# A change to a kernel

A Trainium2 kernel in Tile. Each change is traced through the code before it is run; then its result is given, and at the end why.

## The inputs

From the reference program:

~~~python
D_MODEL = 1024
BATCH = 1
SEQ = 512
DEPTH = 2
GRID_W = 64
CTX_LEN = 256
N_EVEN = (DEPTH + 1) // 2
N_ODD = DEPTH // 2
N_MOD = 6
D_FF = 4 * D_MODEL
HEAD_DIM = D_MODEL // 16
MLA_HEADS = 8
MLA_NOPE = HEAD_DIM
MLA_ROPE = HEAD_DIM // 2
MLA_V = HEAD_DIM
MLA_Q_LORA = 3 * D_MODEL // 8
MLA_KV_LORA = D_MODEL // 4
GQA_HEADS = 8
GQA_KV_HEADS = 2
GQA_DIM = HEAD_DIM
ATTN_PARTS = (MLA_Q_LORA, MLA_KV_LORA, MLA_ROPE,
              GQA_HEADS * GQA_DIM, GQA_KV_HEADS * GQA_DIM, GQA_KV_HEADS * GQA_DIM)
ATTN_IN = sum(ATTN_PARTS)
ATTN_SPLITS = tuple(sum(ATTN_PARTS[:i + 1]) for i in range(len(ATTN_PARTS) - 1))
MIX_WIDTH = MLA_HEADS * MLA_V + GQA_HEADS * GQA_DIM
ROPE_THETA = 10000.0
Q_BLOCK = 128
HYENA_ORDER = 2
HYENA_SHORT = 3
HYENA_BANDS = 8
HYENA_EMB = 1 + 2 * HYENA_BANDS
HYENA_FILTER_HIDDEN = 64
HYENA_FAST_DECAY = 0.3
HYENA_SLOW_DECAY = 1.5
HYENA_TARGET = 1e-2
EPS = 1e-6
kernel_name = "hybrid_mla_gqa_hyena_dit"
F32 = jnp.float32
~~~

The reference program's inputs, by name, type and shape:

~~~text
x: float32 [1, 512, 1024]
c: float32 [1, 1024]
ctx: float32 [1, 256, 1024]
c_ctx: float32 [1024]
w_mod: float32 [2, 1024, 6144]
b_mod: float32 [2, 6144]
norm1_g: float32 [2, 1024]
norm2_g: float32 [2, 1024]
mlp_w1: float32 [2, 1024, 4096]
mlp_w2: float32 [2, 4096, 1024]
a_w_in: float32 [1, 1024, 1440]
a_q_a_g: float32 [1, 384]
a_w_q_b: float32 [1, 384, 768]
a_kv_a_g: float32 [1, 256]
a_w_kv_b: float32 [1, 256, 1024]
a_q_norm_g: float32 [1, 64]
a_k_norm_g: float32 [1, 64]
a_w_out: float32 [1, 1024, 1024]
h_w_in: float32 [1, 1024, 3072]
h_conv_w: float32 [1, 3, 3072]
h_conv_b: float32 [1, 3072]
h_f_w1: float32 [1, 17, 64]
h_f_b1: float32 [1, 64]
h_f_w2: float32 [1, 64, 64]
h_f_b2: float32 [1, 64]
h_f_w3: float32 [1, 64, 64]
h_f_b3: float32 [1, 64]
h_f_freq: float32 [1, 3, 64]
h_f_w4: float32 [1, 64, 4096]
h_skip: float32 [1, 2, 1024]
h_w_out: float32 [1, 1024, 1024]
final_g: float32 [1024]
~~~

## The kernel

This version passes the check below. Parts that the changes do not touch are left out, as marked.

~~~python
import math
from contextlib import ExitStack
import numpy as np
import concourse.bass as bass
import concourse.tile as tile
from concourse import mybir
F32 = mybir.dt.float32
F32R = mybir.dt.float32r
AF = mybir.ActivationFunctionType
ALU = mybir.AluOpType
AX = mybir.AxisListType
P = 128
D, S, C, FF = 1024, 512, 256, 4096
L = S + C
KD = D // P
EPS = 1e-6
QL, KVL, RP, HD = 384, 256, 32, 64
NH = 8
SC_MLA = 1.0 / math.sqrt(96.0)
SC_GQA = 1.0 / math.sqrt(64.0)
MAGIC = 12582912.0
TWO_PI_HI = 6.28125
TWO_PI_LO = 2.0 * math.pi - TWO_PI_HI
HALVES = (slice(0, 256), slice(256, 512))
class Split:
    def __init__(self, hi, lo):
        self.hi, self.lo = hi, lo
    def __getitem__(self, key):
        return Split(self.hi[key], self.lo[key])
class Alias:
    def __init__(self, pool, names):
        self.pool, self.names = pool, names
    def tile(self, shape, dtype, name):
        slot, bufs = self.names[name]
        return self.pool.tile(shape, dtype, name=slot, bufs=bufs)
def f(ap):
    return ap.bitcast(F32)
class Kernel:
    def __init__(self, tc, a, out, dbg=None):
        self.tc, self.nc, self.a, self.out, self.dbg = tc, tc.nc, a, out, dbg or {}
        self.bg = []
    def dump(self, name, ap):
        if name in self.dbg:
            self.nc.sync.dma_start(out=self.dbg[name], in_=ap)
    def rows(self, ap):
        return ap[0].rearrange("(b p o) d -> o b p d", b=2, o=2)
    def tick(self, n=1):
        for _ in range(n):
            while self.bg:
                try:
                    next(self.bg[0])
                    break
                except StopIteration:
                    self.bg.pop(0)
    def zip_bg(self, *lists):
        qs = [list(q) for q in lists]
        while any(qs):
            for q in qs:
                while q:
                    try:
                        next(q[0])
                        break
                    except StopIteration:
                        q.pop(0)
            yield
    def drain(self):
        while self.bg:
            self.tick()
    def mm3(self, ps, w, x, first, last):
        mm = self.nc.tensor.matmul
        mm(ps, w.hi, x.hi, start=first, stop=False)
        mm(ps, w.hi, x.lo, start=False, stop=False)
        mm(ps, w.lo, x.hi, start=False, stop=last)
    def big(self):
        return self.psA.tile([P, 2, 512], F32, name="big")
    def cv(self):
        return self.psB.tile([P, 512], F32, name="cv", bufs=5)
    def sm(self):
        return self.psB.tile([P, 512], F32, name="sm")
    def split_w(self, r3, wp=None):
        nc = self.nc
        wp = wp or self.wp
        kt, n = r3.shape[1], r3.shape[2]
        hi = wp.tile([P, kt, n], F32R, name="whi")
        lo = wp.tile([P, kt, n], F32R, name="wlo")
        nc.scalar.copy(hi, r3)
        nc.vector.tensor_tensor(out=lo, in0=r3, in1=f(hi), op=ALU.subtract)
        return Split(hi, lo)
    def fetch(self, src, kt, n):
        raw = self.wp.tile([P, kt, n], F32, name="wraw")
        self.nc.sync.dma_start(out=raw, in_=src.rearrange("(k p) n -> p k n", p=P))
        return raw
    def weights(self, srcs, kt):
        raw = self.fetch(srcs[0], kt, srcs[0].shape[1])
        for i, src in enumerate(srcs):
            cur, n = raw, src.shape[1]
            if i + 1 < len(srcs):
                raw = self.fetch(srcs[i + 1], kt, srcs[i + 1].shape[1])
            yield [self.split_w(cur[:, :, m:min(m + P, n)]) for m in range(0, n, P)]
    def weight(self, src, kt, n, wps=(None, None)):
        raw = self.fetch(src, kt, n)
        return [self.split_w(raw[:, :, m:min(m + P, n)], wps[m // P]) for m in range(0, n, P)]
    def weight_heads(self, src, kt, heads, e0, en, per):
        raw = self.wp.tile([P, kt, heads, en], F32, name="wraw")
        v = src.rearrange("(k p) (h e) -> p k h e", p=P, e=per)
        for k in range(kt):
            self.nc.sync.dma_start(out=raw[:, k], in_=v[:, k, :, e0:e0 + en])
        return self.split_w(raw.rearrange("p k h e -> p k (h e)"))
    def split_to(self, dst, src, act=True, lo_eng=None):
        nc = self.nc
        if act:
            nc.scalar.copy(dst.hi, src)
        else:
            nc.vector.tensor_copy(dst.hi, src)
        (lo_eng or nc.vector).tensor_tensor(out=dst.lo, in0=src, in1=f(dst.hi), op=ALU.subtract)
    def newton(self, y, v, t, eng=None):
        V = self.nc.vector
        (eng or V).tensor_tensor(out=t, in0=y, in1=y, op=ALU.mult)
        V.scalar_tensor_tensor(out=t, in0=t, scalar=-0.5, in1=v, op0=ALU.mult, op1=ALU.mult)
        V.scalar_tensor_tensor(out=y, in0=t, scalar=1.5, in1=y, op0=ALU.add, op1=ALU.mult)
    def rsqrt_bcast(self, pool, ps, n, inv_n, tag, tmp=None):
        nc = self.nc
        y = pool.tile([P, n], F32, name=tag + "y")
        v = pool.tile([P, n], F32, name=tag + "v")
        t = pool.tile([P, n], F32, name=tmp or tag + "t")
        nc.scalar.activation(out=y, in_=ps, func=AF.Abs_reciprocal_sqrt, bias=self.epsc, scale=inv_n)
        nc.vector.tensor_scalar(out=v, in0=ps, scalar1=inv_n, scalar2=EPS, op0=ALU.mult, op1=ALU.add)
        self.newton(y, v, t)
        return y
    def constants(self):
        nc, a = self.nc, self.a
        cp = self.const
        cst = cp.tile([P, a["k_cst"].shape[1]], F32, name="cst")
# ... lines 134 to 138 left out
        self.ones = cp.tile([P, P], F32, name="ones")
        nc.vector.memset(self.ones, 1.0)
        self.epsc = cp.tile([P, 1], F32, name="epsc")
        nc.vector.memset(self.epsc, EPS)
        self.epsc2 = cp.tile([P, 1], F32, name="epsc2")
    def conditioning(self, tp):
        nc, a = self.nc, self.a
        rows = lambda ap: ap.rearrange("(n p) -> n p", p=P)
        r = tp.tile([16, P], F32, name="crow")
# ... lines 148 to 152 left out
        cc = self.const.tile([P, 16], F32, name="silu")
# ... lines 154 to 156 left out
    def vectors(self, tp):
# ... lines 158 to 160 left out
        A = tp.tile([P, P], F32, name="vA")
        B = tp.tile([P, P], F32, name="vB")
        Cv = tp.tile([32, P], F32, name="vC")
# ... lines 164 to 175 left out
        for i, nm in enumerate(("h_f_b1", "h_f_b2", "h_f_b3")):
# ... lines 177 to 182 left out
        self.Acol = cp.tile([P, P], F32, name="Acol")
        self.Bcol = cp.tile([P, P], F32, name="Bcol")
        self.Ccol = cp.tile([P, 8], F32, name="Ccol")
# ... lines 186 to 192 left out
        B_ = self.Bcol
# ... lines 194 to 201 left out
    def mod_start(self, tp):
        nc, a = self.nc, self.a
        ps = [self.sm() for _ in range(4)]
        self.xnT = tp.tile([P, KD, L], F32, name="xnT")
        xs = []
        for k in range(KD):
            w = tp.tile([P, 2048], F32, name="wm", bufs=3)
            nc.sync.dma_start(out=w, in_=a["w_mod"][0, k * P:(k + 1) * P, 0:2048])
            if 1 <= k < 7:
                xt = tp.tile([P, D], F32, name="n0x", bufs=3)
                t = k - 1
                src = self.rows(a["x"])[t // 2, t % 2] if t < 4 else a["ctx"][0, (t - 4) * P:(t - 3) * P]
                nc.sync.dma_start(out=xt, in_=src)
                xs.append(xt)
# ... lines 216 to 221 left out
    def norm0(self, tp, t, xt):
        nc = self.nc
        xn = tp.tile([P, D], F32, name="n0n", bufs=2)
        st = tp.tile([P, 4], F32, name="n0s", bufs=2)
# ... lines 226 to 231 left out
        for src, dst in ((xt, self.xT), (xn, self.xnT)):
# ... lines 233 to 238 left out
            if src is xt:
                nc.scalar.copy(o, ps)
            else:
                nc.vector.tensor_copy(o, ps)
    def mod_finish(self, tp):
        nc, ps, cp = self.nc, self.mod_ps, self.const
        rows = []
        for n in range(4):
            row = tp.tile([2, 512], F32, name=f"modrow{n}")
            if n % 2:
                nc.vector.tensor_copy(row, ps[n][0:2])
            else:
                nc.scalar.copy(row, ps[n][0:2])
            rows.append(row)
# ... lines 253 to 258 left out
        for v in range(2):
            t = cp.tile([P, 16], F32, name=f"shsc{v}")
# ... lines 261 to 263 left out
            self.shsc.append(t)
    def modulate0(self, h, v, cols):
        nc = self.nc
        for k in range(KD):
            sh, g = self.shsc[v][:, k:k + 1], self.shsc[v][:, 8 + k:9 + k]
            x = self.xnT[:, k, cols]
            nc.vector.tensor_scalar(out=x, in0=x, scalar1=g, scalar2=sh, op0=ALU.mult, op1=ALU.add)
            self.split_to(h[:, k], x)
    def mod_chunks(self, l, ms, res):
        nc, a = self.nc, self.a
        nm = len(ms)
        out = self.const.tile([P, nm, 8], F32, name=f"mod{l}_{ms[0]}")
        for i, m in enumerate(ms):
            res[m] = out[:, i]
        def gen():
            mb = self.mod_bufs
            R = self.modp.tile([P, 4, 32], F32, name="modR", bufs=1)
            for i, m in enumerate(ms):
                acc = self.modp.tile([P, 1024], F32, name="modacc", bufs=1)
                for k in range(KD):
                    w = self.modp.tile([P, 1024], F32, name="modw", bufs=mb)
                    nc.sync.dma_start(out=w, in_=a["w_mod"][l, k * P:(k + 1) * P, m * D:(m + 1) * D])
                    s = self.silu[:, k:k + 1]
                    if l == 0:
                        nc.scalar.activation(out=w if k else acc, in_=w, func=AF.Identity, scale=s)
                        if k:
                            nc.gpsimd.tensor_tensor(out=acc, in0=acc, in1=w, op=ALU.add)
                    elif k == 0:
                        nc.vector.tensor_scalar(out=acc, in0=w, scalar1=s, scalar2=None, op0=ALU.mult)
                    else:
                        nc.vector.scalar_tensor_tensor(out=acc, in0=w, scalar=s, in1=acc, op0=ALU.mult, op1=ALU.add)
                    yield
                tr = self.modp.tile([P, 1024], F32, name="modw", bufs=mb)
# ... lines 297 to 305 left out
            for i, m in enumerate(ms):
                nc.vector.tensor_tensor(out=out[:, i], in0=o[:, i], in1=self.bmod(l, m), op=ALU.add)
                if m in (1, 4):
                    self.fold_gain(out[:, i], self.n1g(l) if m == 1 else self.n2g(l))
            yield
        return gen()
    def fold_gain(self, sc, g):
        self.nc.vector.scalar_tensor_tensor(out=sc, in0=sc, scalar=1.0, in1=g, op0=ALU.add, op1=ALU.mult)
    def inv_rms(self, np_, cols):
        nc = self.nc
        n = cols.stop - cols.start
        ps = self.sm()[:, 0:n]
        acc = np_.tile([P, n], F32, name="nacc")
        for k in range(KD):
            s = acc if k == 0 else np_.tile([P, n], F32, name="nsq")
            nc.scalar.activation(out=s, in_=self.xT[:, k, cols], func=AF.Square)
            if 0 < k < KD - 1:
                nc.vector.tensor_tensor(out=acc, in0=acc, in1=s, op=ALU.add)
# ... lines 324 to 326 left out
    def normT(self, np_, h, gcol, shcol, cols):
        nc = self.nc
        R = self.inv_rms(np_, cols)
        n = cols.stop - cols.start
        for k in range(KD):
            t = np_.tile([P, n], F32, name="nxr")
            u = np_.tile([P, n], F32, name="nu")
            nc.vector.scalar_tensor_tensor(out=t, in0=self.xT[:, k, cols], scalar=gcol[:, k:k + 1], in1=R,
                                           op0=ALU.mult, op1=ALU.mult)
            nc.scalar.activation(out=h.hi[:, k, cols], in_=t, func=AF.Identity, bias=shcol[:, k:k + 1])
            if k % 2:
                nc.scalar.activation(out=u, in_=t, func=AF.Identity, bias=shcol[:, k:k + 1])
            else:
                nc.vector.tensor_scalar(out=u, in0=t, scalar1=shcol[:, k:k + 1], scalar2=None, op0=ALU.add)
            nc.vector.tensor_tensor(out=h.lo[:, k, cols], in0=u, in1=f(h.hi[:, k, cols]), op=ALU.subtract)
    def new_h(self, hp):
        return Split(hp.tile([P, KD, S], F32R, name="h_hi"), hp.tile([P, KD, S], F32R, name="h_lo"))
    def rope(self, pool, out, src, cos, sin, mask, tag):
        nc = self.nc
        sh = pool.tile(list(src.shape), F32, name=tag + "sh")
        b = pool.tile(list(src.shape), F32, name=tag + "b")
        nc.vector.stream_shuffle(sh, src, mask)
        nc.gpsimd.tensor_tensor(out=b, in0=src, in1=cos, op=ALU.mult)
        nc.vector.tensor_tensor(out=sh, in0=sh, in1=sin, op=ALU.mult)
        nc.gpsimd.tensor_tensor(out=out, in0=sh, in1=b, op=ALU.add)
    def row_scale(self, ip, tp, ps, n, scale):
        nc = self.nc
        row = tp.tile([8, S], F32, name="srow")[0:n]
# ... lines 355 to 358 left out
        y = ip.tile([P, 4 * n], F32, name=f"qry{n}")
        v, t_ = (tp.tile([P, 32], F32, name=nm)[:, 0:4 * n] for nm in ("qrv", "qrt"))
# ... lines 361 to 365 left out
    def attn_in(self, hl, hc, w0, gp, ip, tp):
        nc, a = self.nc, self.a
        w_in = a["a_w_in"][0]
        rt = tp.tile([P, 2, S], F32, name="ropet")
# ... lines 370 to 374 left out
        def block_done(fn=None):
            while later:
                later.pop(0)()
            if fn:
                later.append(fn)
            next(hidden, None)
            self.tick(3)
        def proj(ps, w, mn=P):
            for k in range(KD):
                self.mm3(ps[0:mn, 0, :], w[:, k], hl[:, k], k == 0, k == KD - 1)
            for k in range(KD):
                self.mm3(ps[0:mn, 1, 0:C], w[:, k], hc[:, k], k == 0, k == KD - 1)
# ... lines 387 to 390 left out
        for c in range(2):
            w = w0 if c == 0 else next(ws)
            if c == 0:
                p2 = [self.sm(), self.sm()]
# ... lines 395 to 397 left out
            for m in range(2):
                j = 2 * c + m
                ps = p2[m] if c == 0 else self.sm()
                for k in range(KD):
                    if c:
                        self.mm3(ps, w[m][:, k], hl[:, k], k == 0, k == KD - 1)
                s = tp.tile([P, S], F32, name="sqS")
                nc.scalar.activation(out=s, in_=ps, func=AF.Square)
                q0 = tp.tile([P, S], F32, name="gq0")
                nc.scalar.activation(out=q0, in_=ps, func=AF.Identity, scale=self.Ccol[:, 6:7])
                block_done(lambda j=j, s=s: nc.tensor.matmul(pss[0:8], self.ind[:, j, 0:8], s, start=(j == 0), stop=(j == 3)))
                q = gp.tile([P, S], F32, name=f"gq{j}")
# ... lines 410 to 416 left out
        gk = tp.tile([P, L], F32, name="prj", bufs=3)
# ... lines 418 to 420 left out
        gvT = tp.tile([P, L], F32, name="prj", bufs=3)
        nc.scalar.copy(gvT, flat(psv))
        sq = tp.tile([P, L], F32, name="sqL")
# ... lines 424 to 429 left out
        R = self.rsqrt_bcast(tp, flat(pr), L, 1.0 / HD, "r", "sqL")
# ... lines 431 to 435 left out
        for g in range(2):
            st = Split(gp.tile([P, L], F32R, name=f"gK{g}hi"), gp.tile([P, L], F32R, name=f"gK{g}lo"))
            o, x = slice(64 * g, 64 * g + 64), slice(64 - 64 * g, 128 - 64 * g)
            nc.scalar.copy(st.hi[o], gk[o])
            nc.vector.tensor_tensor(out=st.lo[o], in0=gk[o], in1=f(st.hi[o]), op=ALU.subtract)
# ... lines 441 to 443 left out
        self.gV = ip.tile([P, 6, 2, P], F32R, name="gV")
# ... lines 445 to 455 left out
        for m in range(2):
            ps = self.big()
            proj(ps, w[m])
            t = tp.tile([P, L], F32, name="prj", bufs=3)
            nc.scalar.copy(t, flat(ps))
            sq = tp.tile([P, L], F32, name="sqL")
            nc.scalar.activation(out=sq, in_=t, func=AF.Square)
            def stat(m=m, sq=sq):
                for b, n in ((0, S), (1, C)):
                    nc.tensor.matmul(prs[:, b, 0:n], self.ones, sq[:, b * S:b * S + n], start=(m == 0), stop=(m == 1))
# ... lines 466 to 471 left out
        R = self.rsqrt_bcast(tp, flat(prs), L, 1.0 / KVL, "r", "sqL")
        self.ckv = Split(ip.tile([P, 2, L], F32R, name="ckvhi"), ip.tile([P, 2, L], F32R, name="ckvlo"))
# ... lines 474 to 477 left out
        rt = tp.tile([P, 2, S], F32, name="ropet")
        nc.sync.dma_start(out=rt, in_=a["k_rope"][:, 2:4])
        kr = tp.tile([32, L], F32, name="prj", bufs=3)
        nc.scalar.copy(kr, flat(ps)[0:32])
        self.rope(tp, kr[:, 0:S], kr[:, 0:S], rt[0:32, 0], rt[0:32, 1], m8, "rp")
        self.kr = Split(ip.tile([32, L], F32R, name="krhi"), ip.tile([32, L], F32R, name="krlo"))
        self.split_to(self.kr, kr)
        psc = self.sm()
        self.cq = Split(ip.tile([P, 3, S], F32R, name="cqhi"), ip.tile([P, 3, S], F32R, name="cqlo"))
        for c, n in ((0, 256), (1, 128)):
            w = next(ws)
            for mm in range(n // P):
# ... lines 490 to 493 left out
                s = tp.tile([P, S], F32, name="sqS")
                nc.scalar.activation(out=s, in_=ps, func=AF.Square)
                block_done(lambda m=m, s=s: nc.tensor.matmul(psc[0:1], self.ind[:, 4 + m, 8:9], s, start=(m == 0), stop=(m == 2)))
                q0 = tp.tile([P, S], F32, name="gq0")
# ... lines 498 to 502 left out
    def score_tile(self, ap, score, scale_j, t):
# ... lines 504 to 507 left out
        sm = ap.tile([P, 4], F32, name="smx", bufs=12)
# ... lines 509 to 511 left out
        p = ap.tile([P, L], F32, name="prob", bufs=7)
# ... lines 513 to 516 left out
    def heads(self, ap, op, todo, last, bg=1):
        nc = self.nc
        def pair_steps(h, half, Ps, vsel):
# ... lines 520 to 523 left out
            def tr(i):
                pt = self.sm()
                for k2 in range(2):
                    for t in range(2):
                        nc.tensor.transpose(pt[:, 256 * k2 + t * P:256 * k2 + (t + 1) * P],
                                            Ps[t][:, (2 * i + k2) * P:(2 * i + k2 + 1) * P], self.ident)
                hi = ap.tile([P, S], F32R, name="pThi", bufs=3)
                lo = ap.tile([P, S], F32R, name="pTlo", bufs=3)
                self.split_to(Split(hi, lo), pt)
                pts.append((hi, lo))
            def pv(i):
                for k2 in range(2):
                    kt = 2 * i + k2
                    v = vsel(kt)
                    for x in pts[i]:
                        nc.tensor.matmul(po, v, x[:, 256 * k2:256 * k2 + 256],
                                         start=(kt == 0 and x is pts[i][0]), stop=(kt == 5 and x is pts[i][1]))
            for step in ("t0", "t1", "v0", None, "t2", "v1", "v2"):
                if step:
                    (tr if step[0] == "t" else pv)(int(step[1]))
                else:
                    yield
            if half == 1:
                r0 = 64 * (h % 2)
                if h % 2 == 0:
                    self.of = ap.tile([P, S], F32, name="ofull", bufs=2)
                of = self.of
                nc.scalar.copy(of[r0:r0 + 64], self.po[64:128])
                nc.vector.tensor_tensor(out=of[r0:r0 + 64], in0=self.po[0:64], in1=of[r0:r0 + 64], op=ALU.add)
                if h % 2 == 1:
                    O = Split(op.tile([P, S], F32R, name="Ohi"), op.tile([P, S], F32R, name="Olo"))
                    self.split_to(O, of, lo_eng=nc.gpsimd)
                    self.O[h // 2] = O
        def advance(g):
            if g is not None:
                next(g, None)
        for h, prepare in todo:
            score, sj, vsel = prepare()
            for half in range(2):
                back = self.pairs.pop(0) if len(self.pairs) >= 2 else None
                Ps = [self.score_tile(ap, score, sj, 2 * half)]
                advance(back)
# ... lines 566 to 574 left out
    def gqa(self, ap):
        nc = self.nc
        def prepare(h):
            j, h2, g = h // 2, h % 2, h // 4
            qs = ap.tile([P, S], F32R, name="qst", bufs=2)
            o, x = slice(64 * h2, 64 * h2 + 64), slice(64 - 64 * h2, 128 - 64 * h2)
            nc.scalar.copy(qs[o], self.gq[j][o])
            nc.vector.tensor_tensor(out=qs[x], in0=self.gq[j][o], in1=f(qs[o]), op=ALU.subtract)
            def score(s, t):
                q = qs[:, t * P:(t + 1) * P]
                for b, n in ((0, S), (1, C)):
                    sl = slice(b * S, b * S + n)
                    nc.tensor.matmul(s[:, b, 0:n], q, self.gK[g].hi[:, sl], start=True, stop=False)
                    nc.tensor.matmul(s[:, b, 0:n], q, self.gK[g].lo[:, sl], start=False, stop=True)
            return score, h, lambda kt: self.gV[:, kt, g]
        return [(8 + h, lambda h=h: prepare(h)) for h in range(NH)]
    def mla_values(self, mp, gp):
# ... lines 592 to 594 left out
        V = mp.tile([P, 6, NH, P], F32R, name="mV")
        self.mV, self.qr = V, []
        for t in range(6):
            ps = self.sm()
            tok = slice(t * P, (t + 1) * P)
            pso = ps.rearrange("p (h e) -> p h e", h=NH)
            n = 0
# ... lines 602 to 608 left out
        mrope = self.wp.tile([P, 4, S], F32, name="wraw")
        nc.sync.dma_start(out=mrope[:, 0:2], in_=a["k_rope"][:, 2:4])
        wr = self.weight_heads(w_q, 3, NH, 64, 32, 96)
        for g in range(2):
# ... lines 613 to 618 left out
            s = Split(mp.tile([P, S], F32R, name=f"qr{g}hi"), mp.tile([P, S], F32R, name=f"qr{g}lo"))
# ... lines 620 to 622 left out
    def mla(self, ap):
# ... lines 624 to 627 left out
        def prepare(h):
            j = h // 2
            if h % 2 == 0:
# ... lines 631 to 640 left out
                for h2 in range(2):
                    hh = h + h2
                    r = slice(64 * h2, 64 * h2 + 64)
                    K = Split(ap.tile([96, L], F32R, name="mKhi", bufs=2), ap.tile([96, L], F32R, name="mKlo", bufs=2))
                    Q = Split(ap.tile([96, S], F32R, name="mQhi", bufs=2), ap.tile([96, S], F32R, name="mQlo", bufs=2))
                    self.split_to(K[0:64], pkf[r])
                    self.split_to(Q[0:64], psq[r])
                    hr = slice(32 * (hh % 4), 32 * (hh % 4) + 32)
                    for dst, src in ((K.hi[64:96], self.kr.hi), (K.lo[64:96], self.kr.lo),
                                     (Q.hi[64:96], qr[hh // 4].hi[hr]), (Q.lo[64:96], qr[hh // 4].lo[hr])):
                        nc.sync.dma_start(out=f(dst), in_=f(src))
                    self.mkq[hh] = K, Q
            K, Q = self.mkq[h]
            def score(s, t):
                q = Q[:, t * P:(t + 1) * P]
                for b, n in ((0, S), (1, C)):
                    self.mm3(s[:, b, 0:n], q, K[:, b * S:b * S + n], True, True)
            return score, 8, lambda kt: V[:, kt, h]
        return [(h, lambda h=h: prepare(h)) for h in range(NH)]
    def add_proj(self, *args, **kw):
        for _ in self.add_proj_steps(*args, **kw):
            self.tick()
    def add_proj_steps(self, w_src, rows, gcol, rhs, cols=slice(0, S), kept=None):
        nc = self.nc
        kt = len(rows)
        n = cols.stop - cols.start
        for c in range(4):
            src = w_src[rows[0] * P:(rows[0] + kt) * P, 256 * c:256 * c + 256]
            w = kept[2 * c:2 * c + 2] if kept else [None, None]
            if not isinstance(w[0], Split):
                w = self.weight(src, kt, 256, w)
                if kept and kept[2 * c]:
                    kept[2 * c:2 * c + 2] = w
            for m in range(2):
                d = 2 * c + m
                ps = self.sm()[:, 0:n]
                for k in range(kt):
                    self.mm3(ps, w[m][:, k], rhs(k)[:, cols], k == 0, k == kt - 1)
                xt = self.xT[:, d, cols]
                nc.vector.scalar_tensor_tensor(out=xt, in0=ps, scalar=gcol[:, d:d + 1], in1=xt,
                                               op0=ALU.mult, op1=ALU.add)
                yield
    def project_norm_project(self, proj, norm, h, weights):
        A, B = HALVES
# ... lines 685 to 697 left out
    def mlp_up(self, l, h, mp, g, first=()):
        nc, a = self.nc, self.a
        H = []
        def act(ps):
            r = mp.tile([P, S], F32, name="mr", bufs=2)
            nc.scalar.activation(out=r, in_=ps, func=AF.Relu)
            s = mp.tile([P, S], F32, name="ms", bufs=2)
            nc.vector.scalar_tensor_tensor(out=s, in0=ps, scalar=0.0, in1=r, op0=ALU.max, op1=ALU.mult)
            hh = Split(mp.tile([P, S], F32R, name="mHhi", bufs=9), mp.tile([P, S], F32R, name="mHlo", bufs=9))
            self.split_to(hh, s)
            H.append(hh)
            self.tick()
# ... lines 710 to 719 left out
        return H
    def mlp_down(self, l, H, gcol, g, cols=slice(0, S), kept=None):
        self.add_proj(self.a["mlp_w2"][l], list(range(8 * g, 8 * g + 8)), gcol, lambda k: H[k], cols, kept)
    def sine(self, fp, ps, bcol, fcol):
        V = self.nc.vector
        y = fp.tile([P, L], F32, name="prj", bufs=3)[0:64, 0:S]
        t = fp.tile([P, L], F32, name="prj", bufs=3)[0:64, 0:S]
        V.tensor_scalar(out=y, in0=ps, scalar1=bcol, scalar2=fcol, op0=ALU.add, op1=ALU.mult)
        V.tensor_scalar(out=t, in0=y, scalar1=1.0 / (2.0 * math.pi), scalar2=MAGIC, op0=ALU.mult, op1=ALU.add)
        V.tensor_scalar(out=t, in0=t, scalar1=MAGIC, scalar2=None, op0=ALU.subtract)
        V.scalar_tensor_tensor(out=y, in0=t, scalar=-TWO_PI_HI, in1=y, op0=ALU.mult, op1=ALU.add)
        V.scalar_tensor_tensor(out=y, in0=t, scalar=-TWO_PI_LO, in1=y, op0=ALU.mult, op1=ALU.add)
        V.tensor_scalar(out=y, in0=y, scalar1=3.1415925, scalar2=-3.1415925, op0=ALU.min, op1=ALU.max)
        self.nc.scalar.activation(out=y, in_=y, func=AF.Sin)
        return y
    def load_tables(self, pool, names):
        nc, a = self.nc, self.a
        order = {"CET": 0, "SET": 1, "CO": 2, "SO": 3, "CE": 4, "SE": 5}
        res = {}
        for n in names:
            i = order[n]
            hi = pool.tile([P, 2, 256], F32R, name=n + "hi", bufs=1)
            lo = pool.tile([P, 2, 256], F32R, name=n + "lo", bufs=1)
            nc.gpsimd.dma_start(out=hi, in_=a["k_dft"][:, i, 0])
            nc.gpsimd.dma_start(out=lo, in_=a["k_dft"][:, i, 1])
            res[n] = Split(hi, lo)
        return res
    def filter_mlp(self, fp, cp):
        nc, a = self.nc, self.a
        ft = fp.tile([P, L], F32, name="prj", bufs=3)[0:17, 0:S]
        ws = fp.tile([P, L], F32, name="sqL")
# ... lines 751 to 762 left out
        self.h3 = cp.tile([P, S], F32R, name="h3st", bufs=1)
# ... lines 764 to 766 left out
    def filter_unit(self, fp, T, n, c, kdst):
        nc, a = self.nc, self.a
        ch = slice(256 * c, 256 * c + 256)
        wf = fp.tile([64, 2, 256], F32, name="w4raw", bufs=1)
        for dr in range(2):
            nc.sync.dma_start(out=wf[:, dr], in_=a["h_f_w4"][0][:, (dr * 2 + n) * D + 256 * c:(dr * 2 + n) * D + 256 * c + 256])
        win = fp.tile([P, 4, 256], F32, name="win", bufs=1)
        nc.sync.dma_start(out=win, in_=a["k_win"][:, :, ch])
        skip = fp.tile([P, 256], F32, name="skip")
        nc.scalar.dma_start(out=skip, in_=a["h_skip"][0, n:n + 1, ch].broadcast_to([P, 256]))
        eo, spl = [], []
        for i, op in enumerate((ALU.add, ALU.subtract)):
            ws = fp.tile([64, 256], F32, name="w4s")
            nc.vector.tensor_tensor(out=ws, in0=wf[:, 0], in1=wf[:, 1], op=op)
            w2 = Split(fp.tile([P, 256], F32R, name="w4hi"), fp.tile([P, 256], F32R, name="w4lo"))
# ... lines 782 to 785 left out
            e = fp.tile([P, 4, 256], F32, name=f"eo{i}", bufs=1)
            for t2 in range(2):
                ps = self.sm()
                for tt in range(2):
                    t = 2 * t2 + tt
                    par, blk = t // 2, t % 2
                    lhs = self.h3[:, 256 * blk + par:256 * blk + 256:2]
                    o = ps[:, 256 * tt:256 * tt + 256]
                    nc.tensor.matmul(o, lhs, w2.hi, start=True, stop=False)
                    nc.tensor.matmul(o, lhs, w2.lo, start=False, stop=True)
                nc.vector.tensor_tensor(out=e[:, 2 * t2:2 * t2 + 2], in0=ps.rearrange("p (t n) -> p t n", t=2),
                                        in1=win[:, 2 * t2:2 * t2 + 2], op=ALU.mult)
            eo.append(e)
            yield
        pn = self.sm()
        sq = fp.tile([P, 4, 256], F32, name="eohi", bufs=2)
        sq2 = fp.tile([P, 4, 256], F32, name="eolo", bufs=2)
# ... lines 803 to 808 left out
        v = fp.tile([P, 256], F32, name="fv")
        y = fp.tile([P, 256], F32, name="fy")
        t_ = fp.tile([P, 256], F32, name="ft")
# ... lines 812 to 818 left out
        for i in range(2):
            s = Split(fp.tile([P, 4, 256], F32R, name="eohi", bufs=2), fp.tile([P, 4, 256], F32R, name="eolo", bufs=2))
# ... lines 821 to 827 left out
        for i, (te, to) in enumerate((("CET", "CO"), ("SET", "SO"))):
            pe, po = self.sm(), self.sm()
            if i:
                yield
            for ps, tab, off in ((pe, T[te], 0), (po, T[to], 2)):
                for ft in range(2):
                    for tt in range(2):
                        self.mm3(ps[:, 256 * ft:256 * ft + 256], tab[:, tt, ft * P:(ft + 1) * P],
                                 spl[i][:, off + tt], tt == 0, tt == 1)
            ka = fp.tile([P, 2, 256], F32, name="ka")
            kb = fp.tile([P, 2, 256], F32, name="kb")
            v3 = lambda ap: ap.rearrange("p (t n) -> p t n", t=2)
            nc.vector.tensor_tensor(out=ka, in0=v3(pe), in1=yb, op=ALU.mult)
            nc.vector.tensor_tensor(out=kb, in0=v3(po), in1=yb, op=ALU.mult)
            if i == 0:
                nc.gpsimd.tensor_tensor(out=ka, in0=ka, in1=sb, op=ALU.add)
            K = fp.tile([P, 2, 512], F32, name="Kout")
            nc.gpsimd.tensor_tensor(out=v3(K[:, 0]), in0=ka, in1=kb, op=ALU.add)
            if i == 0:
                nc.gpsimd.tensor_tensor(out=v3(K[:, 1]), in0=ka, in1=kb, op=ALU.subtract)
            else:
                nc.gpsimd.tensor_tensor(out=v3(K[:, 1]), in0=kb, in1=ka, op=ALU.subtract)
            nc.sync.dma_start(out=kdst[:, 2 * i:2 * i + 2], in_=K)
    def hyena_conv(self, hp, T, u, K):
        nc = self.nc
        ps = {}
        for nm, off in (("CO", 2), ("CET", 0), ("SO", 2), ("SET", 0)):
            p = self.cv()
            for ft in range(2):
                for tt in range(2):
                    self.mm3(p[:, 256 * ft:256 * ft + 256], T[nm][:, tt, ft * P:(ft + 1) * P],
                             u[:, off + tt], tt == 0, tt == 1)
            ps[nm] = p
        tl = lambda n, b=1: hp.tile([P, 512], F32, name=n, bufs=b)
        V, G, A = nc.vector, nc.gpsimd, nc.scalar
        tt = lambda e, o, x, y, op: e.tensor_tensor(out=o, in0=x, in1=y, op=op)
        cb, sb = tl("fcb"), tl("fsb")
        A.copy(cb, ps["CO"])
        A.copy(sb, ps["SO"])
        Ur1, Ur2, Us1, Us2 = tl("Ur1"), tl("Ur2"), tl("Us1"), tl("Us2")
        tt(V, Ur1, ps["CET"], cb, ALU.add)
        tt(V, Ur2, ps["CET"], cb, ALU.subtract)
        tt(V, Us1, ps["SET"], sb, ALU.add)
        tt(V, Us2, sb, ps["SET"], ALU.subtract)
        Y = []
        for Ur, Us, kr, ks in ((Ur1, Us1, 0, 2), (Ur2, Us2, 1, 3)):
            Yr, t2 = tl("Yr%d" % kr), tl("ftmp", 2)
            tt(V, Yr, Ur, K[:, kr], ALU.mult)
            tt(G, t2, Us, K[:, ks], ALU.mult)
            tt(G, Ur, Ur, K[:, ks], ALU.mult)
            tt(V, Us, Us, K[:, kr], ALU.mult)
            tt(V, Yr, Yr, t2, ALU.subtract)
            tt(V, Ur, Ur, Us, ALU.add)
            Y.append((Yr, Ur))
        (Yr1, Ys1), (Yr2, Ys2) = Y
        res = {}
        for nm, x, y, op in (("CE", Yr1, Yr2, ALU.add), ("SE", Ys1, Ys2, ALU.subtract),
                             ("CO", Yr1, Yr2, ALU.subtract), ("SO", Ys1, Ys2, ALU.add)):
            t = tl("fcmb", 2)
            tt(G if nm in ("CO", "SO") else V, t, x, y, op)
            s = Split(hp.tile([P, 512], F32R, name="P%shi" % nm, bufs=1), hp.tile([P, 512], F32R, name="P%slo" % nm, bufs=1))
            self.split_to(s, t)
            res[nm] = s
        return res
    def hyena(self, h, zp, first, open_hp, kdram, gcol, finish):
        nc, a = self.nc, self.a
        w_in, w_out = a["h_w_in"][0], a["h_w_out"][0]
        Z, Y = {}, {}
        def shorts(c, nm, base, m, ps):
            ct = (base + 256 * c) // P + m
            t = zp.tile([P, S], F32, name="z" + nm, bufs=4 if nm == "x2" else 2)
            nc.scalar.activation(out=t, in_=ps, func=AF.Identity, bias=self.cb(ct), scale=self.cw(1, ct))
            for o0, i0, n, tap in ((1, 256, 255, 0), (0, 256, 256, 2), (256, 0, 256, 0), (256, 1, 255, 2)):
                nc.vector.scalar_tensor_tensor(out=t[:, o0:o0 + n], in0=ps[:, i0:i0 + n], scalar=self.cw(tap, ct),
                                               in1=t[:, o0:o0 + n], op0=ALU.mult, op1=ALU.add)
            Z[c][nm].append(t)
        def project(c, parts=(("v", 2048), ("x1", 0), ("x2", 1024))):
            z = Z.setdefault(c, {})
            for nm, base in parts:
                col = base + 256 * c
                w = self.weight(w_in[:, col:col + 256], KD, 256)
                z[nm] = []
                for m in range(2):
                    ps = self.sm()
                    for k in range(KD):
                        self.mm3(ps, w[m][:, k], h[:, k], k == 0, k == KD - 1)
                    shorts(c, nm, base, m, ps)
                    yield
        def chunk(c):
            z = Z[c]
            u = Split(hp.tile([P, 4, 256], F32R, name="uhi", bufs=1), hp.tile([P, 4, 256], F32R, name="ulo", bufs=1))
            x1 = hp.tile([P, 4, 256], F32, name="x1T", bufs=1)
            for nm in ("v", "x1"):
                for o in range(2):
                    ps = self.cv()
                    for tt in range(2):
                        for m in range(2):
                            nc.tensor.transpose(ps[:, 256 * tt + m * P:256 * tt + (m + 1) * P],
                                                z[nm][m][:, 256 * o + 128 * tt:256 * o + 128 * tt + 128], self.ident)
                    pv = ps.rearrange("p (t n) -> p t n", t=2)
                    if nm == "v":
                        self.split_to(u[:, 2 * o:2 * o + 2], pv)
                    else:
                        nc.scalar.copy(x1[:, 2 * o:2 * o + 2], pv)
            K = hp.tile([P, 4, 512], F32, name="Kin", bufs=1)
            nc.sync.dma_start(out=K, in_=kdram[0][c])
            yield 1
            Pm = self.hyena_conv(hp, T, u, K)
            yield 2
            u = Split(hp.tile([P, 4, 256], F32R, name="uhi", bufs=1), hp.tile([P, 4, 256], F32R, name="ulo", bufs=1))
            for o, tabs in ((0, ("CE", "SE")), (1, ("CO", "SO"))):
                ps = self.cv()
                for tt in range(2):
                    n = 0
                    for nm in tabs:
                        for ft in range(2):
                            self.mm3(ps[:, 256 * tt:256 * tt + 256], T[nm][:, ft, tt * P:(tt + 1) * P],
                                     Pm[nm][:, 256 * ft:256 * ft + 256], n == 0, n == 3)
                            n += 1
                t = hp.tile([P, 2, 256], F32, name="y1", bufs=2)
                nc.vector.tensor_tensor(out=t, in0=ps.rearrange("p (t n) -> p t n", t=2),
                                        in1=x1[:, 2 * o:2 * o + 2], op=ALU.mult)
                self.split_to(u[:, 2 * o:2 * o + 2], t)
            K = hp.tile([P, 4, 512], F32, name="Kin", bufs=1)
            nc.sync.dma_start(out=K, in_=kdram[1][c])
            yield 3
            Pm = self.hyena_conv(hp, T, u, K)
            yield 4
            for m in range(2):
                ps = self.cv()
                for o, tabs in ((0, ("CE", "SE")), (1, ("CO", "SO"))):
                    n = 0
                    for nm in tabs:
                        for ft in range(2):
                            self.mm3(ps[:, 256 * o:256 * o + 256], Pm[nm][:, 256 * ft + m * P:256 * ft + (m + 1) * P],
                                     T[nm][:, ft, :], n == 0, n == 3)
                            n += 1
                t = hp.tile([P, 2, 256], F32, name="y1", bufs=2)
                nc.vector.tensor_tensor(out=t, in0=ps.rearrange("p (o m) -> p o m", o=2), in1=z["x2"][m].rearrange("p (o m) -> p o m", o=2), op=ALU.mult)
                s = Split(hp.tile([P, S], F32R, name="yhi", bufs=4), hp.tile([P, S], F32R, name="ylo", bufs=4))
                self.split_to(s, t.rearrange("p o m -> p (o m)"))
                Y[2 * c + m] = s
        wo = lambda c, cols=slice(0, S), kept=None: self.add_proj_steps(
            w_out, list(range(2 * c - 2, 2 * c + 2)), gcol, lambda k: Y[2 * c - 2 + k], cols, kept)
        Z[0] = {"v": []}
        for m in range(2):
            shorts(0, "v", 2048, m, first[m])
        hp = open_hp()
        T = self.load_tables(hp, ("CET", "SET", "CO", "SO", "CE", "SE"))
        for _ in project(0, (("x1", 0), ("x2", 1024))):
            pass
        for c in range(4):
            other = project(c + 1) if c < 3 else wo(1)
            for n in chunk(c):
                for _ in range((0, 1, 2, 1, 2)[n] if c < 3 else (0, 0, 3, 1, 4)[n]):
                    next(other, None)
            for _ in other:
                pass
        kept = [Alias(p, {"whi": (hi, b), "wlo": (lo, b)}) for p, hi, lo, b in (
            (zp, "zv", "zx1", 2), (zp, "zv", "zx1", 2), (hp, "fcb", "fsb", 1), (hp, "Yr0", "Yr1", 1),
            *((hp, f"P{nm}hi", f"P{nm}lo", 1) for nm in ("CE", "SE", "CO", "SO")))]
        def last(hf):
            for _ in wo(3, hf, kept):
                pass
        return finish(last)
    def final(self, fp, hf):
        nc = self.nc
        o = hf // 256
        R = self.inv_rms(fp, slice(hf, hf + 256))
        xn = fp.tile([P, KD, 256], F32, name="fxn", bufs=1)
        for k in range(KD):
            nc.vector.scalar_tensor_tensor(out=xn[:, k], in0=self.xT[:, k, hf:hf + 256], scalar=self.fing(k), in1=R,
                                           op0=ALU.mult, op1=ALU.mult)
        for b in range(2):
            res = fp.tile([P, D], F32, name="fo")
            for h in range(2):
                ps = self.sm()
                for k4 in range(4):
                    nc.tensor.transpose(ps[:, k4 * P:(k4 + 1) * P], xn[:, 4 * h + k4, b * P:(b + 1) * P], self.ident)
                if h:
                    nc.scalar.copy(res[:, 512:1024], ps)
                else:
                    nc.vector.tensor_copy(res[:, 0:512], ps)
            nc.sync.dma_start(out=self.rows(self.out)[o, b], in_=res)
    def build(self, stage=99):
        tc, nc, a = self.tc, self.nc, self.a
        pool = tc.tile_pool
        with ExitStack() as es:
            E = es.enter_context
            self.const = E(pool(name="const", bufs=1))
            dram = E(pool(name="dram", bufs=1, space=bass.MemoryType.DRAM))
            self.wp = E(pool(name="wp", bufs=2))
            kd = [[dram.tile([P, 4, 512], F32, name=f"kd{n}_{c}") for c in range(4)] for n in range(2)]
            self.xT = E(pool(name="pers", bufs=1, side="right")).tile([P, KD, S], F32, name="xT")
            self.constants()
            self.O = {}
            ps_es = E(ExitStack())
            psum = lambda **kw: ps_es.enter_context(pool(space=bass.MemoryType.PSUM, **kw))
            self.psA = psum(name="psA", bufs=2)
            self.psB = psum(name="psB", bufs=4)
            with pool(name="hp0", bufs=1) as hp0:
                m0 = {}
                self.mod_bufs = 3
                mod_es = E(ExitStack())
                self.modp = mod_es.enter_context(pool(name="modp", bufs=1))
                self.bg = [self.mod_chunks(0, (2, 3, 4, 5), m0)]
                with pool(name="setup", bufs=1, side="right") as tp:
# ... lines 1035 to 1039 left out
                    hl, hc = (Split(hp0.tile([P, KD, n], F32R, name=nm + "_hi"), hp0.tile([P, KD, n], F32R, name=nm + "_lo"))
                              for nm, n in (("hl", S), ("hc", C)))
                    self.modulate0(hl, 0, slice(0, S))
                    self.modulate0(hc, 1, slice(S, L))
                if stage == 1:
                    self.dump("hl", f(hl.hi))
# ... lines 1046 to 1058 left out
            with pool(name="mp", bufs=1) as mp, pool(name="ap", bufs=1) as ap:
                wo = a["a_w_out"][0]
                with pool(name="gx", bufs=1) as gx:
                    self.bg = [self.mla_values(mp, gx)]
# ... lines 1063 to 1066 left out
                with pool(name="kq", bufs=1) as kq:
                    todo = self.mla(kq)
                    self.heads(ap, op, todo[:1], False)
                    self.heads(ap, op, [], False)
                    self.bg = [self.add_proj_steps(wo, (4, 5, 6, 7), m0[2], lambda k: self.O[4 + k])]
                    self.heads(ap, op, todo[1:], True, 2)
                    self.drain()
            ip_es.close()
            hp_es = E(ExitStack())
            hp = hp_es.enter_context(pool(name="hp", bufs=1, side="right"))
            np_es = E(ExitStack())
            wx = np_es.enter_context(pool(name="wx", bufs=2, side="right"))
            np_ = np_es.enter_context(pool(name="np", bufs=2, side="right"))
            kept = [np_es.enter_context(pool(name="kept", bufs=8, side="right"))] * 8
            nc.scalar.activation(out=self.epsc2, in_=self.epsc, func=AF.Abs_reciprocal_sqrt)
            ps_es.close()
            self.psB = psum(name="psC", bufs=8)
            h = self.new_h(hp)
            first = self.project_norm_project(
                lambda hf: self.add_proj(wo, (0, 1, 2, 3), m0[2], lambda k: self.O[k], hf, kept),
                lambda hf: self.normT(np_, h, m0[4], m0[3], hf), h,
                lambda: self.weight(a["mlp_w1"][0][:, 0:256], KD, 256, (wx, wx)))
            op_es.close()
# ... lines 1090 to 1094 left out
            with pool(name="mlp", bufs=1) as mp:
                with ExitStack() as bg_es:
                    for g in range(4):
                        H = self.mlp_up(0, h, mp, g, () if g else first)
                        if g == 0:
# ... lines 1100 to 1102 left out
                            T = self.load_tables(fp, ("CET", "SET", "CO", "SO"))
# ... lines 1104 to 1111 left out
                wx = np_es.enter_context(pool(name="wx2", bufs=2, side="right"))
                h = self.new_h(hp)
                with pool(name="np2", bufs=2) as np_, pool(name="kept", bufs=4) as kp:
                    kept = [kp] * 4 + [None] * 4
                    first = self.project_norm_project(
                        lambda hf: self.mlp_down(0, H, m0[5], 3, hf, kept),
                        lambda hf: self.normT(np_, h, m1[1], m1[0], hf), h,
                        lambda: self.weight(a["h_w_in"][0][:, 2048:2304], KD, 256, (wx, wx)))
            self.dump("xT", self.xT)
            if stage == 3:
                return
            hy_es = E(ExitStack())
            zp = hy_es.enter_context(pool(name="zp", bufs=1))
            hy = []
            def open_hy():
                np_es.close()
                ps_es.close()
                self.psB = psum(name="psD", bufs=3)
                hy.append(hy_es.enter_context(pool(name="hy", bufs=1)))
                return hy[0]
            def finish(proj):
                ps_es.close()
                self.psB = psum(name="psE", bufs=8)
                h = self.new_h(hp)
                np_ = Alias(hy[0], {"nacc": ("Ur1", 1), "nsq": ("ftmp", 2), "ny": ("Us1", 1), "nv": ("Us2", 1),
                                    "nt": ("Ur2", 1), "nxr": ("fcmb", 2), "nu": ("y1", 2)})
                wx = (Alias(hy[0], {"whi": ("uhi", 1), "wlo": ("ulo", 1)}),
                      Alias(hy[0], {"whi": ("x1T", 1), "wlo": ("Kin", 1)}))
                return h, self.project_norm_project(
                    proj, lambda hf: self.normT(np_, h, m1[4], m1[3], hf), h,
                    lambda: self.weight(a["mlp_w1"][1][:, 0:256], KD, 256, wx))
            h, first = self.hyena(h, zp, first, open_hy, kd, m1[2], finish)
            self.dump("xT", self.xT)
            if stage == 4:
                return
            hy_es.close()
            with pool(name="mlp", bufs=1, side="right") as mp:
                H = self.mlp_up(1, h, mp, 0, first)
                for g in range(3):
                    self.mlp_down(1, H, m1[5], g)
                    H = self.mlp_up(1, h, mp, g + 1)
                with pool(name="fin", bufs=2) as fp, pool(name="kept", bufs=6) as kp:
                    kept = [kp] * 6 + [None] * 2
                    for hf in HALVES:
                        self.mlp_down(1, H, m1[5], 3, hf, kept)
                        self.final(fp, hf.start)
def _r12(x):
    u = np.ascontiguousarray(x, np.float32).view(np.uint32).astype(np.uint64)
    u = (u + 0x7FF + ((u >> 12) & 1)) >> 12 << 12
    return u.astype(np.uint32).view(np.float32)
def _tables():
# ... lines 1163 to 1179 left out
    for i, w in enumerate((HD, RP)):
        nf = w // 4
        inv = (np.float32(10000.0) ** (-np.arange(nf, dtype=np.float32) / np.float32(nf))).astype(np.float32)
        for p in range(P):
            e = p % w
            pos = row if e < w // 2 else col
            ang = pos.astype(np.float32) * inv[e % nf]
            rope[p, 2 * i] = np.cos(ang.astype(np.float64))
            rope[p, 2 * i + 1] = np.sin(ang.astype(np.float64)) * (-1.0 if e % (w // 2) < nf else 1.0)
    t["k_rope"] = rope
    th = 2.0 * np.pi * (np.arange(256)[:, None] + 0.5) / 1024.0
# ... lines 1191 to 1209 left out
_INS = ["x", "c", "ctx", "c_ctx", "w_mod", "b_mod", "norm1_g", "norm2_g", "mlp_w1", "mlp_w2", "a_w_in",
# ... lines 1211 to 1213 left out
def kernel(**inputs):
    import concourse.bacc as _bacc
    from concourse.bass_utils import run_bass_kernel_spmd as _run
    nc = _bacc.Bacc("TRN2", target_bir_lowering=False, num_devices=1)
    arrays, aps = {}, {}
    data = {n: np.ascontiguousarray(inputs[n]) for n in _INS}
    data.update(_tables())
    for name, arr in data.items():
        arrays[f"in_{name}"] = arr
        aps[name] = nc.dram_tensor(f"in_{name}", arr.shape, mybir.dt.from_np(arr.dtype), kind="ExternalInput").ap()
    out = nc.dram_tensor("out_0", (1, S, D), F32, kind="ExternalOutput").ap()
# ... lines 1225 to 1229 left out
~~~

## The check

Each version is built for the chip and then run in the instruction-level simulator with its race detector on. The run must end, and the outputs must be finite and agree with the reference within bounds. A version can fail by a data race, a semaphore race, a deadlock, NaN or inf, wrong values, a read of memory that it has not written, or a refusal by the build. The simulator fills memory that was never written with NaN and refuses most reads of bytes that still belong to an earlier tile. Tile gives a tile its slot at its first write; tiles of one tag take their slots in the order in which the code first writes them, while other ready work may be reordered; a deadlock over slots is found when the kernel is built.

## Change 1, to the kernel above

~~~diff
--- before.py
+++ after.py
@@ -1,4 +1,5 @@
 import math
+from itertools import chain
 from contextlib import ExitStack
 import numpy as np
 import concourse.bass as bass
@@ -895,13 +896,13 @@
         Z, Y = {}, {}
         def shorts(c, nm, base, m, ps):
             ct = (base + 256 * c) // P + m
-            t = zp.tile([P, S], F32, name="z" + nm, bufs=4 if nm == "x2" else 2)
+            t = zp.tile([P, S], F32, name="z" + nm, bufs=2)
             nc.scalar.activation(out=t, in_=ps, func=AF.Identity, bias=self.cb(ct), scale=self.cw(1, ct))
             for o0, i0, n, tap in ((1, 256, 255, 0), (0, 256, 256, 2), (256, 0, 256, 0), (256, 1, 255, 2)):
                 nc.vector.scalar_tensor_tensor(out=t[:, o0:o0 + n], in0=ps[:, i0:i0 + n], scalar=self.cw(tap, ct),
                                                in1=t[:, o0:o0 + n], op0=ALU.mult, op1=ALU.add)
             Z[c][nm].append(t)
-        def project(c, parts=(("v", 2048), ("x1", 0), ("x2", 1024))):
+        def project(c, parts):
             z = Z.setdefault(c, {})
             for nm, base in parts:
                 col = base + 256 * c
@@ -967,19 +968,20 @@
                 s = Split(hp.tile([P, S], F32R, name="yhi", bufs=4), hp.tile([P, S], F32R, name="ylo", bufs=4))
                 self.split_to(s, t.rearrange("p o m -> p (o m)"))
                 Y[2 * c + m] = s
-        wo = lambda c, cols=slice(0, S), kept=None: self.add_proj_steps(
-            w_out, list(range(2 * c - 2, 2 * c + 2)), gcol, lambda k: Y[2 * c - 2 + k], cols, kept)
+        wo = lambda r0, r1, cols=slice(0, S), kept=None: self.add_proj_steps(
+            w_out, list(range(r0, r1)), gcol, lambda k: Y[r0 + k], cols, kept)
         Z[0] = {"v": []}
         for m in range(2):
             shorts(0, "v", 2048, m, first[m])
         hp = open_hp()
         T = self.load_tables(hp, ("CET", "SET", "CO", "SO", "CE", "SE"))
-        for _ in project(0, (("x1", 0), ("x2", 1024))):
+        for _ in project(0, (("x1", 0),)):
             pass
         for c in range(4):
-            other = project(c + 1) if c < 3 else wo(1)
+            other = chain(project(c, (("x2", 1024),)),
+                          project(c + 1, (("v", 2048), ("x1", 0))) if c < 3 else wo(0, 6))
             for n in chunk(c):
-                for _ in range((0, 1, 2, 1, 2)[n] if c < 3 else (0, 0, 3, 1, 4)[n]):
+                for _ in range((0, 1, 2, 1, 2)[n] if c < 3 else (0, 1, 3, 2, 4)[n]):
                     next(other, None)
             for _ in other:
                 pass
@@ -987,7 +989,7 @@
             (zp, "zv", "zx1", 2), (zp, "zv", "zx1", 2), (hp, "fcb", "fsb", 1), (hp, "Yr0", "Yr1", 1),
             *((hp, f"P{nm}hi", f"P{nm}lo", 1) for nm in ("CE", "SE", "CO", "SO")))]
         def last(hf):
-            for _ in wo(3, hf, kept):
+            for _ in wo(6, 8, hf, kept):
                 pass
         return finish(last)
     def final(self, fp, hf):
~~~

### Trace

1. The diff, hunk by hunk.
   - Import: `from itertools import chain`, a Python name only.
   - `shorts`: tag `zx2` in pool `zp` goes from 4 slots to 2. Tags `zv` and `zx1` stay at 2.
   - `project(c, parts)` loses its default.
   - `wo` takes `(r0, r1, cols, kept)` in place of `c`. It touches row blocks of `w_out`, the dictionary `Y`, tags `wraw`/`whi`/`wlo` and PSUM tag `sm`.
   - Before the loop only `x1` of chunk 0 is projected.
   - In the loop, `other` is a chain of chunk c's own `x2` and then the next chunk's `v` and `x1`, or `wo(0, 6)` at c = 3. The step counts at c = 3 become (0, 1, 3, 2, 4).
   - `last`: `wo(6, 8, hf, kept)`.

2. Python names and dictionary order. Does `chunk(0)` find its entries? `Z[0] = {"v": []}` is filled by `shorts(0, "v", ...)`, and `project(0, (("x1", 0),))` then adds `z["x1"]` through `setdefault`. `chunk(c)` reads `z["x2"][m]` only after `yield 4`. At c < 3 the counts are one step at yield 1 and two at yield 2, so both `x2` steps have run by yield 2. At c = 3 they are one and three: both `x2` steps plus two `wo` steps. For chunk 1, `v` and `x1` come from steps 3 to 6 of chunk 0's chain, and the closing `for _ in other` finishes any remainder. `chain(...)` builds generators whose bodies start at the first `next`, so building them early reads nothing. Every key exists when it is read.

3. `zx2` with two slots. Chunk 0's pair is written during chunk 0 and read after its `yield 4`. Chunk 1's pair is first written in chunk 1, after those reads in code. At most two are live, so the slots suffice, provided the reads of `z["x2"]` themselves can run. Those reads produce `t` in `y1` and depend on `cv` banks and `Pm` only. For `zv`, chunk c's pair is read by the transposes ahead of `yield 1`, and chunk c+1's `v` is written from step 3. That also fits.

4. Shapes in `wo`. `wo(0, 6)` gives `rows` = 0..5, kt = 6, source rows 0 to 767, `wraw` [128, 6, 256], and `whi`/`wlo` [128, 6, 128]. `project` already uses kt = 8 (`KD`) in the same tags, so each slot is large enough. `wo(6, 8)` gives kt = 2 and source rows 768 to 1023. Its kept weights are [128, 2, 128], 1,024 bytes per partition, in aliased slots of 2,048 bytes (`zv`, `fcb`, `Yr0`, `PCEhi`). The two calls cover rows 0..7 once each, so the sum into `xT` is complete. Operands and engines are unchanged: fp32r matmuls into `sm`, then a VectorE update with one PSUM input.

5. The lifetime of the `Y` tiles. The writing lines are unchanged: `s = Split(hp.tile([P, S], F32R, name="yhi", bufs=4), hp.tile([P, S], F32R, name="ylo", bufs=4))`, `self.split_to(s, ...)` and `Y[2 * c + m] = s`. Chunk 0 makes Y0 and Y1, chunk 1 makes Y2 and Y3, chunk 2 makes Y4 and Y5, and chunk 3 makes Y6 and Y7. There are four slots each for `yhi` and `ylo`, so Y0..Y3 fill them. Y4 must take the slot of a tile whose last reader has finished.

6. Who reads Y0..Y3 in the old code? `wo(1)` gave `range(0, 4)`, so Y0..Y3 only, and `wo(3)` gave 4..7. Y4's first write stood earlier in the code than `wo(1)`, but `wo(1)` needed neither Y4 nor anything made from it. Its matmuls could therefore be scheduled ahead while Y4's `split_to` waited for a slot. Four slots matched groups of four rows exactly.

7. Who reads them now? The lambda is `lambda k: Y[r0 + k]`, with r0 = 0 and k = 0..5. In `add_proj_steps`, each output block d runs `for k in range(kt): self.mm3(ps, w[m][:, k], rhs(k)[:, cols], k == 0, k == kt - 1)`. The first trip, d = 0, reads Y0, Y1, Y2, Y3, Y4, Y5 into one accumulation. A middle trip, d = 4, and the last, d = 7, do the same. Y0's last reader is thus in d = 7, and so is that of Y1, Y2 and Y3.

8. Could scheduling out of code order break the knot? The question is whether all reads of any one of Y0..Y3 can be done before Y4 is written. Reading Y0 in d = 7 needs that block's `ps = self.sm()`. Pool `psD` was opened with `bufs=3`, and `sm` gives no count of its own, so it has three slots. Block d = 3 needs the slot of an earlier `sm` tile. With d = 0, 1 and 2 holding the three, a slot is released only after the `scalar_tensor_tensor` that reads the finished sum, and that sum includes k = 4 and k = 5. Those read Y4 and Y5. So d = 7 cannot begin its matmuls until earlier blocks have consumed Y4.

9. The cycle is closed: Y4's first write (a ScalarE copy into `s.hi`) waits for one of the four `yhi` slots. Those slots wait for the reads of Y0..Y3 in d = 7. That block waits for `sm` slots from blocks that have read Y4. Y4 cannot be read before it is written. No other reader of Y0..Y3 exists in `hyena`, which is printed whole, and the `hp` inside it is the `hy` pool returned by `open_hp()`, so no alias adds slots. `ylo` has the same count and the same cycle.

10. Could memory be overwritten in place of waiting, giving wrong values? Tile frees a slot only after a release that depends on all accessors of the old tile, so Y0 keeps its bytes and the new tile waits. A stale read does not arise.

11. The remaining place, the tail. `last` reads Y6 and Y7 for both halves, and those would take slots freed by `wo(0, 6)`. It lies behind the cycle and adds no earlier fault. `project_norm_project` is partly left out, but nothing here rests on it. On space, `zx2` shrinks by two 2 KiB slots and no tag grows, so no refusal for space comes from the change.

12. Weighing. Names, `Z` order, weight shapes and the smaller `zx2` all hold. The one fault is certain on every schedule: six `Y` tiles must be live together for the first output block of `wo(0, 6)`, while `yhi` and `ylo` hold four. The forecast is a slot deadlock, found while the kernel is scheduled at build time, before any value is computed.

Verdict before the run: it deadlocks (chance of passing: 3 in 100).

### Result

The version deadlocked.

~~~text
DeadlockException: Deadlock detected!
Tile yhi_10504 (needed by I-10506, InstTensorCopy from kernel.py::113) is waiting for a slot of tag 'yhi' (without tag= or offset=, a tile's tag is its name) of pool 'hy' (bufs=4); all of that tag's slots are held by yhi_9346, yhi_9377, yhi_9925, yhi_9956.
Tile whi_10860 (needed by I-10862, InstTensorCopy from kernel.py::87) is waiting for a slot of tag 'whi' (without tag= or offset=, a tile's tag is its name) of pool 'wp' (bufs=2); all of that tag's slots are held by whi_10748, whi_10752.
Tile wraw_11062 (needed by I-11063, InstDMACopy from kernel.py::92) is waiting for a slot of tag 'wraw' (without tag= or offset=, a tile's tag is its name) of pool 'wp' (bufs=2); all of that tag's slots are held by wraw_10858, wraw_11012.
Tile y1_10823 (needed by I-10824, InstTensorTensor from kernel.py::949) is waiting for a slot of tag 'y1' (without tag= or offset=, a tile's tag is its name) of pool 'hy' (bufs=2); all of that tag's slots are held by y1_10502, y1_10533.
If the tiles on a line above must be live at the same time, raise bufs= for their tag or give some of them another tag.
  line 1227, in kernel: with tile.TileContext(nc) as tc:
~~~

## Trying a fix

Steps 5 to 9 of the trace found this fault. The message's first line shows it: yhi_10504, needed by I-10506, waits in pool 'hy' with bufs=4, held by yhi_9346, yhi_9377, yhi_9925 and yhi_9956. `wo(0, 6)` requires six slots each for `yhi` and `ylo`.

~~~diff
--- before.py
+++ after.py
@@ -966,5 +966,5 @@
                 t = hp.tile([P, 2, 256], F32, name="y1", bufs=2)
                 nc.vector.tensor_tensor(out=t, in0=ps.rearrange("p (o m) -> p o m", o=2), in1=z["x2"][m].rearrange("p (o m) -> p o m", o=2), op=ALU.mult)
-                s = Split(hp.tile([P, S], F32R, name="yhi", bufs=4), hp.tile([P, S], F32R, name="ylo", bufs=4))
+                s = Split(hp.tile([P, S], F32R, name="yhi", bufs=6), hp.tile([P, S], F32R, name="ylo", bufs=6))
                 self.split_to(s, t.rearrange("p o m -> p (o m)"))
                 Y[2 * c + m] = s
~~~

Six slots hold Y0 to Y5. At c = 3 the counts total ten steps, two for `x2` and eight for `wo(0, 6)`, so every read of Y0 and Y1 precedes the writes of Y6 and Y7. The new risk is space: `hy` grows by 8 KiB per partition while `zx2` returns 4 KiB. The printed tiles leave likely room for the net 4 KiB, but left-out lines keep the total open. Chance of passing: 80 in 100.

The patched version was refused by the build.

~~~text
ValueError: Not enough space for pool "hy" with 112 kb per partition, max_allocated=0 in MemoryType.SB. There was 109.625 kb per partition left
  Pool allocated at kernel.py:1132
  line 1228, in kernel: Kernel(tc, aps, out).build()
  line 1017, in build: with ExitStack() as es:
~~~

### A second try, on top of the first

The slot fault no longer shows. The first try's patch fell short on space: the build now refuses pool "hy", which needs 112 kb per partition where 109.625 kb is left. The printed tiles recount to that figure: 104 KiB with four `yhi` and four `ylo` slots, plus two 2 KiB slots for each tag. `zx2` gave back only 4 KiB, in `zp`, so 2.375 kb is missing. One 2 KiB slot is too little; giving up two is enough. `fcmb` and `y1` each have a second slot, and every printed user writes a tile, reads it and ends with it before writing the next. `finish` reuses both tags for `nxr` and `nu` in `normT`, with the same pattern, so its counts must follow. The six `Y` slots stay.

~~~diff
--- before.py
+++ after.py
@@ -885,5 +885,5 @@
         for nm, x, y, op in (("CE", Yr1, Yr2, ALU.add), ("SE", Ys1, Ys2, ALU.subtract),
                              ("CO", Yr1, Yr2, ALU.subtract), ("SO", Ys1, Ys2, ALU.add)):
-            t = tl("fcmb", 2)
+            t = tl("fcmb")
             tt(G if nm in ("CO", "SO") else V, t, x, y, op)
             s = Split(hp.tile([P, 512], F32R, name="P%shi" % nm, bufs=1), hp.tile([P, 512], F32R, name="P%slo" % nm, bufs=1))
@@ -946,5 +946,5 @@
                                      Pm[nm][:, 256 * ft:256 * ft + 256], n == 0, n == 3)
                             n += 1
-                t = hp.tile([P, 2, 256], F32, name="y1", bufs=2)
+                t = hp.tile([P, 2, 256], F32, name="y1", bufs=1)
                 nc.vector.tensor_tensor(out=t, in0=ps.rearrange("p (t n) -> p t n", t=2),
                                         in1=x1[:, 2 * o:2 * o + 2], op=ALU.mult)
@@ -964,5 +964,5 @@
                                      T[nm][:, ft, :], n == 0, n == 3)
                             n += 1
-                t = hp.tile([P, 2, 256], F32, name="y1", bufs=2)
+                t = hp.tile([P, 2, 256], F32, name="y1", bufs=1)
                 nc.vector.tensor_tensor(out=t, in0=ps.rearrange("p (o m) -> p o m", o=2), in1=z["x2"][m].rearrange("p (o m) -> p o m", o=2), op=ALU.mult)
                 s = Split(hp.tile([P, S], F32R, name="yhi", bufs=6), hp.tile([P, S], F32R, name="ylo", bufs=6))
@@ -1137,5 +1137,5 @@
                 h = self.new_h(hp)
                 np_ = Alias(hy[0], {"nacc": ("Ur1", 1), "nsq": ("ftmp", 2), "ny": ("Us1", 1), "nv": ("Us2", 1),
-                                    "nt": ("Ur2", 1), "nxr": ("fcmb", 2), "nu": ("y1", 2)})
+                                    "nt": ("Ur2", 1), "nxr": ("fcmb", 1), "nu": ("y1", 1)})
                 wx = (Alias(hy[0], {"whi": ("uhi", 1), "wlo": ("ulo", 1)}),
                       Alias(hy[0], {"whi": ("x1T", 1), "wlo": ("Kin", 1)}))
~~~

Two slots fewer bring `hy` to 108 kb against 109.625 kb left. With one slot, each `fcmb` or `y1` tile waits only for reads that stand earlier in the code, and the same holds for `nxr` and `nu`, so no new cycle is expected. The remaining risk is a slot cycle in left-out lines of `project_norm_project`, or another fault behind the space refusal. Both appear small. Chance of passing: 89 in 100.

The patched version passed the check.

The run confirms that six slots per tag remove the deadlock and that `hy` now fits; the patched version was not run on a chip. The patch cures the fault and keeps the change whole. It gives up the overlap that second slots of `fcmb` and `y1` allowed, in `normT` too. "The slot fault no longer shows" proved nothing: the pool was refused before ordering began. `ftmp` also has a second slot of 2 KiB, but no run here gave it up.

## Why change 1 failed

The rule comes from the setting: a tile takes its slot at its first write and waits until a holder is released, so tiles need slots together when the earlier ones cannot have their last reads before the later ones are written. In the passing kernel four slots were enough because `wo(1)` read only rows 0 to 3.

The second fault has its own rule: a pool reserves, for each tag, its slot count times its largest tile, and that total has to fit in what the open pools leave.

On a chip. The build stops while the instructions are being ordered, so no program exists and nothing reaches a chip.

The trace in hindsight. The true cause was reached: step 7 decided it with the slots counted in step 5, and step 9 closed the cycle. Step 8 is false in "With d = 0, 1 and 2 holding the three". `weight` makes two `Split` pairs per pass and `whi` has two slots, so only d = 0 and 1 have weights; block d = 2 issues no matmul. Step 9 repeats it in "That block waits for `sm` slots"; the message lists `whi` and no `sm` tile. Step 3 is also false in "depend on `cv` banks and `Pm` only": each `t` needs a `y1` slot too, freed only after `split_to` has written `yhi` and `ylo`. No slip changes the cycle: the `whi` slots keep d = 2 to d = 7 behind d = 0 and d = 1, and neither of these can finish before it reads Y4.

To carry over. When a change makes a computation, such as an accumulation, read more tiles of one tag, count those tiles against that tag's `bufs`, and where they are more, check whether the earlier ones can have all their reads before the missing ones are written. Before raising `bufs`, add the new slots to the pool's total.
